# A change to a kernel

A Trainium2 kernel in raw Bass. Each change is traced through the code before it is run; then its result is given, and at the end why.

## The inputs

From the reference program:

~~~python
D_MODEL = 1024
BATCH = 1
SEQ = 512
DEPTH = 2
DEC_BATCH = 1
DEC_SEQ = 64
PAST_LEN = 512
CHUNK = 64
N_A_LAYERS = DEPTH // 2
N_B_LAYERS = DEPTH - N_A_LAYERS
M_HEADS = 8
M_DV = D_MODEL // M_HEADS
M_DK = M_DV // 2
M_IN = 2 * M_HEADS * M_DK + 2 * D_MODEL + 2 * M_HEADS
A_HEADS = 8
A_DH = D_MODEL // (2 * A_HEADS)
N_BUCKETS = 32
MAX_DISTANCE = 128
Q_BLOCK = 128
D_FF = -(-8 * D_MODEL // (3 * 256)) * 256
EPS = 1e-6
NEG_BIG = -1e30
kernel_name = 'yoco_mlstm_diffattn_stream_step'
_drawn_inputs = setup_inputs
def setup_inputs(seed: int = 0) -> dict:
    key = jax.random.key(seed)
    ks = jax.random.split(key, 40)
    def nrm(k, shape, scale):
        return jax.random.normal(k, shape, jnp.float32) * scale
    def gain(k, shape):
        return 1.0 + nrm(k, shape, 0.02)
    fan = D_MODEL ** -0.5
    b_in = nrm(ks[12], (N_A_LAYERS, M_HEADS), 0.1)
    b_f = jnp.linspace(3.0, 6.0, M_HEADS, dtype=jnp.float32)[None, :] + nrm(ks[13], (N_A_LAYERS, M_HEADS), 0.1)
    return {
        'x_prompt': nrm(ks[0], (BATCH, SEQ, D_MODEL), 1.0),
        'x_sample': nrm(ks[1], (DEC_BATCH, DEC_SEQ, D_MODEL), 1.0),
        'c_prompt': nrm(ks[2], (BATCH, D_MODEL), 1.0),
        'c_sample': nrm(ks[3], (DEC_BATCH, D_MODEL), 1.0),
        'state_mlstm_C': nrm(ks[4], (N_A_LAYERS, DEC_BATCH, M_HEADS, M_DK, M_DV), 0.1),
        'state_mlstm_n': nrm(ks[5], (N_A_LAYERS, DEC_BATCH, M_HEADS, M_DK), 0.1),
        'state_mlstm_m': jax.random.uniform(ks[6], (N_A_LAYERS, DEC_BATCH, M_HEADS), jnp.float32, 0.0, 2.0),
        'cache_k': nrm(ks[7], (DEC_BATCH, PAST_LEN, A_HEADS, 2, A_DH), 1.0),
        'cache_v': nrm(ks[8], (DEC_BATCH, PAST_LEN, A_HEADS, 2 * A_DH), 1.0),
        'ada_w': nrm(ks[9], (DEPTH, D_MODEL, 6 * D_MODEL), 0.5 * fan),
        'ada_b': nrm(ks[10], (DEPTH, 6 * D_MODEL), 0.02),
        'norm_g': gain(ks[11], (DEPTH, 2, D_MODEL)),
        'mlstm_w_in': nrm(ks[14], (N_A_LAYERS, D_MODEL, M_IN), fan),
        'mlstm_b_gates': jnp.concatenate([b_in, b_f], axis=-1),
        'mlstm_head_g': gain(ks[15], (N_A_LAYERS, M_HEADS, M_DV)),
        'mlstm_w_out': nrm(ks[16], (N_A_LAYERS, D_MODEL, D_MODEL), fan),
        'kv_norm_g': gain(ks[17], (D_MODEL,)),
        'w_k': nrm(ks[18], (D_MODEL, D_MODEL), fan),
        'w_v': nrm(ks[19], (D_MODEL, D_MODEL), fan),
        'k_norm_g': gain(ks[20], (A_DH,)),
        'attn_w_q': nrm(ks[21], (N_B_LAYERS, D_MODEL, D_MODEL), fan),
        'q_norm_g': gain(ks[22], (N_B_LAYERS, A_DH)),
        'attn_lambda': nrm(ks[23], (N_B_LAYERS, 4, A_DH), 0.1),
        'attn_head_g': gain(ks[24], (N_B_LAYERS, 2 * A_DH)),
        'attn_w_o': nrm(ks[25], (N_B_LAYERS, D_MODEL, D_MODEL), fan),
        'rel_bias': nrm(ks[26], (N_BUCKETS, A_HEADS), 0.5),
        'ffn_w_gate': nrm(ks[27], (DEPTH, D_MODEL, D_FF), fan),
        'ffn_w_up': nrm(ks[28], (DEPTH, D_MODEL, D_FF), fan),
        'ffn_w_down': nrm(ks[29], (DEPTH, D_FF, D_MODEL), D_FF ** -0.5),
    }
def setup_inputs(seed=0):
    import zlib
    import numpy as np
    out = dict(_drawn_inputs(seed))
    spreads = {}
    factors = {'mlstm_head_g': 8.0,
     'kv_norm_g': 2.85,
     'k_norm_g': 2.943,
     'q_norm_g': 8.0,
     'attn_head_g': 99.202,
     'cache_v': 35.438}
    for name, (base, spread) in spreads.items():
        noise = np.random.default_rng([zlib.crc32(name.encode()), seed]).standard_normal(out[name].shape)
        drawn = base * np.exp(spread * noise) if base else spread * noise
        out[name] = __import__('jax').numpy.asarray(drawn.astype(out[name].dtype))
    for name, factor in factors.items():
        out[name] = (out[name] * factor).astype(out[name].dtype)
    return out
~~~

## The kernel

This version passes the check below. Parts that the changes do not touch are left out, as marked.

~~~python
import math
from contextlib import ExitStack
import numpy as np
import concourse.bass as bass
from concourse import mybir
F32 = mybir.dt.float32
F32R = mybir.dt.float32r
ALU = mybir.AluOpType
ACT = mybir.ActivationFunctionType
AX = mybir.AxisListType
P = 128
D = 1024
# ... lines 13 to 18 left out
TT = 5
H = 8
# ... lines 21 to 33 left out
U_AK = U_FFN0 + 2 * FFN_HALF
U_AQ0, U_AV, U_AQ, U_AO = U_AK + 8, U_AK + 10, U_AK + 16, U_AK + 24
U_FFN1 = U_AK + 32
def down_units():
    return [f + hf * FFN_HALF + 2 * FH for f in (U_FFN0, U_FFN1) for hf in range(2)]
def is_down(u):
    return any(d <= u < d + KT for d in down_units())
def stream_index(u):
    d = sum(1 for v in range(u) if is_down(v))
    if is_down(u):
        return d
    moved = 8 if U_AQ0 <= u < U_AV else -2 if U_AV <= u < U_AQ + 2 else 0
    return u - d + moved
ADA_START = 16
ADA_QUADS = 48
C_ID, C_MEAN, C_BLK, C_HEAD, C_OHC, C_CAUSAL, C_SEL2, C_ONE = 0, 128, 256, 384, 512, 576, 704, 768
NCONST = 776
S_NG, S_KVG, S_MHG, S_KG, S_QG, S_AHG, S_BG, S_M0, S_LAM, S_ADAB = 0, 64, 80, 88, 89, 90, 91, 92, 93, 349
NSMALL = S_ADAB + 192
A_IN, A_HN, A_FFN0, A_KV, A_Q, A_O, A_FFN1 = range(7)
BUF = [0, 1, 0, 1, 0, 0, 1]
SHIFT = [0, 0, 1, 0, 1, 0, 1]
# ... lines 56 to 61 stand in the diff
class Steps:
    def __init__(self, eng, sem):
        self.eng, self.sem, self.n, self.turns = eng, sem, 0, 0
    def __call__(self, ins):
        ins.then_inc(self.sem, 1)
        self.n += 1
    def wait(self, but=0):
        self.eng.wait_ge(self.sem, self.turns + (self.n - but))
def loop(eng, count, body, steps=None, per_turn=0):
    if count == 1:
        body(0)
        return
    start = steps.n if steps else 0
    with eng.Fori(0, count) as i:
        if steps:
            steps.turns = i * per_turn
        body(i)
    if steps:
        assert steps.n - start == per_turn, (steps.n - start, per_turn)
        steps.n, steps.turns = start + per_turn * count, 0
def build(nc, x_in, cond, consts, small, oh_line, table, w_stream, w_down, ada_w, c0n_in, kcache, vcache,
          line_dram, y_out, cp_out, cs_out, m_out, k_out, vp_out, vs_out):
    with ExitStack() as ctx:
        sem = lambda name: ctx.enter_context(nc.semaphore(name))
        psum = ctx.enter_context(nc.psum_tensor("psum", [P, 8, 512], F32))
# ... lines 87 to 111 left out
        tmp = new("tmp", [P, 6, T])
# ... lines 113 to 132 left out
        kw = at("kw", [P, TT, H, DK], off + 8 * T * 4)
        vm = at("vm", [P, TT, H, 130], off + (8 * T + TT * H * DK) * 4)
        assert (8 * T + TT * H * (DK + 130)) * 4 <= 2 * FH * T * 4
# ... lines 136 to 154 left out
        v_sb = [at(f"v_sb{nh}", [P, TT, 512], values_at + nh * TT * 512 * 4) for nh in range(2)]
        qn_off = arena + (H * T + TT * D) * 4
# ... lines 157 to 205 left out
        v_tail = sem("v_tail")
# ... lines 207 to 226 left out
        ksq_ready, kms_ready, ky_ready, kz_ready, k_ready = (
            sem(n) for n in ("ksq_ready", "kms_ready", "ky_ready", "kz_ready", "k_ready"))
# ... lines 229 to 264 left out
        ssq, den5, z5, y5, t5, f5 = (tiny[:, c:c + TT] for c in (88, 93, 98, 103, 108, 113))
# ... lines 266 to 273 left out
        rcol = tiny[:, 120:125]
# ... lines 275 to 287 left out
        def wait_evac(eng, u0, i=0):
            if u0 // 2 > 0:
                eng.wait_ge(evac[u0 % 2], i + u0 // 2)
# ... lines 291 to 293 left out
        def _(sp):
# ... lines 295 to 304 left out
            def load_quad(q, parts):
# ... lines 306 to 309 left out
                for j in parts:
                    sp.dma_start(ada_quad[:, j].rearrange("p k c -> p (k c)"), ada_w[ADA_QUADS + 4 * q + j]).then_inc(quad_in, 16)
            def load_pairs(u0, pairs, ada0=None):
                def pair(i):
                    for j in range(2):
                        load_unit(u0 + j, i)
                        if ada0 is not None:
                            load_ada(ada0 + j, i)
# ... lines 318 to 390 left out
            def load_head(h):
# ... lines 392 to 396 left out
                elif h == 1:
                    sp.wait_ge(unit_done, U_AQ + 2)
# ... lines 399 to 406 left out
            for u in range(U_AK, U_AQ + 3):
# ... lines 408 to 419 left out
            for h in range(1, H):
                load_unit(U_AQ + 2 + h) if h < H - 2 else load_out(h - (H - 2))
                load_head(h)
                if h == 1:
                    sp.wait_ge(evac[1], (U_AQ + 2) // 2)
                    sp.wait_ge(v_tail, 4)
                    for nh in range(2):
                        c = slice(512 * nh, 512 * nh + 512)
                        sp.dma_start(vp_out[:, :, c], v_sb[nh][:, 0:4, :]).then_inc(kv_stored, 16)
                        sp.dma_start(vs_out[:, c], v_sb[nh][0:TS, 4, :]).then_inc(kv_stored, 16)
# ... lines 430 to 444 left out
        def _(pool):
            steps = Steps(pool, pool_step)
            def split_unit(u0, i=0, parts=None, used=None):
                s, n = u0 % 2, (FH if is_down(u0) else KT)
                src = raw[:, s, 0:n * P]
                hi, lo = ((parts or w_parts[s])[part][:, 0:n].rearrange("p k c -> p (k c)") for part in range(2))
# ... lines 451 to 453 left out
                elif u0 >= 2 and parts is None:
# ... lines 455 to 472 left out
            split_unit(2, parts=w_q1)
# ... lines 474 to 477 left out
            for h in range(-1, H):
                split_unit(U_AQ + 3 + h)
# ... lines 480 to 533 left out
        def _(pe):
            mm = pe.matmul
            def project(u0, i, parts, nk=KT, shift=0, ready=None, bank=None, k0=0, k1=None, weights=None):
# ... lines 537 to 542 left out
                for k in range(k0, nk if k1 is None else k1):
                    if ready:
                        pe.wait_ge(ready[0], ready[1] + k)
                    for n, (wp, ap) in enumerate(SPLIT3):
                        for half in range(2):
                            n_cols = HT + 2 * (half and shift)
                            last = mm(psum[:, b + half, 0:n_cols], weights[wp][:, k, :],
                                      parts[ap][:, k, half * HT:half * HT + n_cols],
                                      start=(k == 0 and n == 0), stop=(k == nk - 1 and n == 2))
                if k1 is None:
                    last.then_inc(unit_done, 1)
            def matvec(rows, w, done):
                for k in range(KT):
                    for j in range(4):
                        r = slice(32 * j, 32 * j + 32)
                        last = mm(by_unit(rows[r]), cs_col(k), w(k)[:, :, r], start=(k == 0), stop=(k == KT - 1))
                last.then_inc(done, 1)
            def modulate(p):
                for half in range(2):
                    pe.wait_ge(ada_in[half], 16 * (p + 1))
                matvec(pair_rows(p), lambda k: ada_ring[:, :, k, :], ada_mv)
            def modulate_four(q, i=0):
# ... lines 565 to 571 stand in the diff
                        u = u0 + 4 * nh + kp
                        s = u % 2
                        pe.wait_ge(lo_split, u + 1)
                        for kk in range(2):
# ... lines 576 to 590 stand in the diff
                            modulate(ada0 + 2 * nh + kp // 2)
                        if between is not None:
                            between(4 * nh + kp)
            def norm_sums(n):
                pe.wait_ge(acc_done, 8 * n + 8)
                for half in range(2):
                    last = mm(psum[:, 6 + half, 0:HT], mean_sq,
                              tmp[:, 1, half * HT:(half + 1) * HT], start=True, stop=True)
                last.then_inc(ms_ready, 1)
            pe.wait_ge(line_in, 32)
            for half in range(2):
                n = LINE // 2
                mm(psum[0:H, 2 + half, 0:n], tab_sb[:, :], oh_sb[:, half * n:(half + 1) * n],
                   start=True, stop=True).then_inc(line_mm, 1)
            pe.wait_ge(params_ready, 64)
            norm_sums(N_IN)
            def first_step(k):
                if k == 0:
                    pe.wait_ge(line_done, 2)
                for u in range(2):
                    project(u, 0, act[0], ready=(lo_ready[A_IN], 1), k0=k, k1=k + 1 if k < KT - 1 else None)
            def first_pair(g):
# ... lines 613 to 615 left out
                elif g == 2:
# ... lines 617 to 632 left out
            def columns():
                pe.wait_ge(floor_ready, 1)
                for r, c in ((R_A, 0), (R_FLOOR, 40)):
                    for tt in range(TT):
# ... lines 637 to 639 left out
                mm(psum[:, 6, 80:120], one_col[0:H].broadcast_to([H, P]), ends, start=True, stop=True)
                for h in range(H):
                    o, c = DK * (h % 2), 120 + 4 * (h // 2)
                    last = mm(psum[o:o + DK, 6, c:c + 4], ident[0:H, h:h + 1].broadcast_to([H, DK]), wend, start=True, stop=True)
                last.then_inc(acol_mm, 1)
            def turn_keys(tt):
                if tt >= TT:
# ... lines 647 to 658 left out
            project_values(U_V, A_IN, 0, ada0=4, between=turn_keys)
            pe.wait_ge(v_tail, 2)
            pe.wait_ge(vones, 1)
            pe.wait_ge(kw_ready, TT)
# ... lines 663 to 665 left out
            def core_scores(h):
# ... lines 667 to 669 left out
                for j in range(4):
                    mm(psum[:, 2, j * P:(j + 1) * P], k[:, j * P:(j + 1) * P], q[:, j * P:(j + 1) * P], start=True, stop=True)
                mm(psum[0:TS, 3, 0:TS], k[:, TP:T], q[:, TP:T], start=True, stop=True).then_inc(s_ready, 1)
            def core_state(p):
# ... lines 674 to 676 left out
                for j in range(TT):
                    n = P if j < 4 else TS
                    b, c = (3, TS + 129 * j) if j < 3 else (4, P + 129 * (j - 3))
                    for a in range(2):
                        last = mm(psum[a * DK:(a + 1) * DK, b, c:c + 129], kw[0:n, j, 2 * p + a, :], vm[0:n, j, 2 * p + a, 0:129],
                                  start=True, stop=True)
                last.then_inc(state_mm, 1)
            def core_values(h):
# ... lines 685 to 691 left out
                for j in range(TT):
                    n = P if j < 4 else TS
                    if j > 0:
                        mm(out_tile(j), qw[:, p, j * P:j * P + n], c_sb[j - 1][:, a, :] if j < 4 else c0n[:, p, a, :], start=True, stop=False)
                    last = mm(out_tile(j), pbuf[:, h % 2, j * P:j * P + n], vm[:, j, h, 0:129], start=(j == 0), stop=True)
# ... lines 697 to 741 left out
            def out_pair(hf, n):
# ... lines 743 to 745 left out
                def product(j, bank, stop=True):
                    g = 7 * n + j
                    pe.wait_ge(ring_lo, 28 * hf + g + 1)
                    for k in range(MK):
                        for i, (wp, ap) in enumerate(SPLIT3):
                            last = mm(psum[:, bank, 0:HT], w_ring[:, (g + 2) % 4, wp, k, :], mixed(j, ap, k),
                                      start=(k == 0 and i == 0), stop=(stop and k == MK - 1 and i == 2))
                    return last
                def last_tile(j, half, bank, start=False):
                    for i, (wp, ap) in enumerate(SPLIT3):
                        last = mm(psum[:, bank, 0:HT], w_last[j][:, wp, :], hid[ap][:, 2 * MK, half * HT:(half + 1) * HT],
# ... lines 757 to 760 left out
                elif n == 1:
# ... lines 762 to 826 left out
                        project(d + 3, i, hid, nk=FH)
                    loop(pe, KT // 2 - 1, down_pair)
            ffn(U_FFN0, A_FFN0, N_FFN0, 0)
            def head_sums(c0, i=0):
                pe.wait_ge(ksq_ready, i * 2 + (c0 + 1))
                if c0 > 0:
                    pe.wait_ge(ky_ready, i * 2 + c0)
                    pe.wait_ge(kz_ready, i * 2 + c0)
                else:
                    pe.wait_ge(rstd_ready, 3)
                for half in range(2):
                    last = mm(psum[:, 6 + half, 0:HT], cst[:, C_BLK:C_BLK + P], ksq[:, half * HT:(half + 1) * HT],
                              start=True, stop=True)
                last.then_inc(kms_ready, 1)
            def att_scores(g):
                h, qt = divmod(g, 5)
                if qt == 0:
                    pe.wait_ge(stream_in[h % 2], 80 * (h // 2 + 1))
# ... lines 845 to 852 stand in the diff
                    for c in range(2):
                        r = slice(DK * c, DK * c + DK)
                        last = mm(psum[:, b + c, 0:nk], q_sb[r, h % 2, qt * P:(qt + 1) * P], kt_sb[h][r, 0:nk], start=True, stop=True)
                else:
                    for c in range(2):
                        r = slice(DK * c, DK * c + DK)
                        q = q_sb[r, h % 2, TP:T]
                        mm(psum[r, b, 0:HT], q, kc_sb[h % 2][r, 0:HT], start=True, stop=True)
                        mm(psum[r, b + 1, 0:PAST - HT], q, kc_sb[h % 2][r, HT:PAST], start=True, stop=True)
                        last = mm(psum[r, b + 1, PAST - HT:HT], q, kt_sb[h][r, TP:T], start=True, stop=True)
                last.then_inc(sc_mm, 1)
            project(U_AK, 0, act[1], ready=(lo_ready[A_KV], 1))
            pe.wait_ge(ms_read, 2)
            pe.wait_ge(y0_ready, 2)
            pe.wait_ge(mod_ready, 4)
            norm_sums(N_KV)
            for tt in range(TT):
                t0 = min(tt * P, T - P)
                last = mm(psum[:, 4, tt:tt + 1], tmp[:, 1, t0:t0 + P], cst[:, C_MEAN:C_MEAN + 1], start=True, stop=True)
            last.then_inc(ms_ready, 1)
            project(U_AK + 1, 0, act[1])
            head_sums(0)
            def key_pair(i):
                project(U_AK + 2, i, act[1])
                head_sums(1, i)
                project(U_AK + 3, i, act[1])
                head_sums(2, i)
            loop(pe, 3, key_pair)
# ... lines 881 to 889 stand in the diff
                    pe.wait_ge(lo_split, u + 1)
                    if n == 2:
                        pe.wait_ge(kz_ready, H + 2)
                    else:
                        wait_evac(pe, u + 1)
                elif i0 == 24:
                    pe.wait_ge(q_half_read, n - 1)
                for i in range(i0, i1):
                    half, j = divmod(i, 3 * KT)
                    wp, ap = SPLIT3[j % 3]
                    n_cols = HT + 2 * half
                    last = mm(psum[:, 7, 0:n_cols], w_parts[u % 2][wp][:, j // 3, :],
                              act[0][ap][:, j // 3, half * HT:half * HT + n_cols], start=(j == 0), stop=(j == 3 * KT - 1))
                if i1 == 24:
                    last.then_inc(q_half_mm, 1)
                elif i1 == 48:
                    last.then_inc(unit_done, 1)
            def query_sums(n):
                pe.wait_ge(ksq_ready, H + n + 1)
                pe.wait_ge(kz_ready, H + n)
                if n >= 3:
                    pe.wait_ge(oz_ready, n - 2)
                mm(psum[:, 6, :], cst[:, C_BLK:C_BLK + P], ksq[:, 0:TP], start=True, stop=True)
            def query_sums_sample(n, late=False):
                if n >= 2:
                    pe.wait_ge(at_ready, 5 * n - 6 + late)
                mm(psum[:, 4, 384:448], cst[:, C_BLK:C_BLK + P], ksq[:, TP:T], start=True, stop=True).then_inc(kms_ready, 1)
            def att_turn(g):
                h, qt = divmod(g, 5)
# ... lines 919 to 924 stand in the diff
                    pe.wait_ge(o_out, h)
                elif qt == 2 and h >= 1:
                    pe.wait_ge(oz_ready, h)
                p = sc[:, g % 3]
                if qt < 4:
                    for kt in range(qt + 1):
                        last = pe.transpose(psum[:, 4, kt * P:(kt + 1) * P], p[:, kt * P:(kt + 1) * P], ident)
                else:
                    for kt in range(5):
                        n = P if kt < 4 else TS
                        last = mm(psum[0:n, 4, kt * DK:(kt + 1) * DK], p[:, kt * P:kt * P + n], selr[:, h % 2, :],
                                  start=True, stop=True)
                last.then_inc(at_mm, 1)
            def att_values(g):
                h, qt = divmod(g, 5)
                pe.wait_ge(at_ready, g + 1)
                if h >= 1:
                    pe.wait_ge(o_out, h)
                if qt == 4 and h + 2 < H:
                    pe.wait_ge(kz_ready, H + h + 3)
                if qt < 4:
                    for kt in range(qt + 1):
                        last = mm(psum[:, 5, qt * P:(qt + 1) * P], v_sb[h // 4][:, kt, h % 4 * P:(h % 4 + 1) * P],
                                  atr[:, g % 2, kt * P:(kt + 1) * P], start=(kt == 0), stop=(kt == qt))
                else:
                    for kt in range(5):
                        n = P if kt < 4 else TS
                        w = vc_sb[h % 2][:, kt, :] if kt < 4 else v_sb[h // 4][0:TS, 4, h % 4 * P:(h % 4 + 1) * P]
                        last = mm(psum[:, 4, 448:512], w, atr[0:n, g % 2, kt * DK:(kt + 1) * DK], start=(kt == 0), stop=(kt == 4))
                last.then_inc(av_done, 1)
            def att_sums(h):
                pe.wait_ge(osq_ready, h + 1)
                pe.wait_ge(kz_ready, min(2 * H, H + h + 3))
                if h >= 1:
                    pe.wait_ge(oz_ready, h)
                mm(psum[:, 6, :], mean_sq, tmp[:, 0, 0:TP], start=True, stop=True)
            def att_sums_sample(h, late=False):
                pe.wait_ge(o_out, h + 1)
                pe.wait_ge(at_ready, min(5 * H, 5 * h + 6 + late))
                mm(psum[:, 4, 448:512], mean_sq, tmp[:, 0, TP:T], start=True, stop=True).then_inc(oms_ready, 1)
            def out_part(f):
# ... lines 966 to 968 left out
                if f == 0:
                    pe.wait_ge(evac[(U_AQ + 7) % 2], (U_AQ + 7) // 2 + 1)
                    pe.wait_ge(lo_ready[A_O], 4)
                elif n < 3:
                    pe.wait_ge(o_half_read, f)
                elif c == 0:
                    pe.wait_ge(scored, 5 * H)
                for k in range(4):
                    for i, (wp, ap) in enumerate(SPLIT3):
                        last = mm(psum[:, 7 if n < 3 else c, 0:HT], w_parts[u % 2][wp][:, 4 * j + k, :],
                                  head_part(ap, k, half * HT, (half + 1) * HT),
                                  start=(k == 0 and i == 0), stop=(n < 3 and k == 3 and i == 2))
                if c == 3:
                    last.then_inc(unit_done, 1)
                elif n < 3:
                    last.then_inc(o_half_mm, 1)
            def out_tile(n, j, k, bank, start, last_k=False):
                u, part = U_AO + n, OUT_PARTS[n][1]
                for i, (wp, ap) in enumerate(SPLIT3):
                    for half in range(2):
                        last = mm(psum[:, bank + half, 0:HT], w_parts[u % 2][wp][:, 4 * j + k, :],
# ... lines 990 to 996 stand in the diff
                late = p >= H - 2
                if g == 0:
                    query_part(2, 0, 24)
                if g < 5 * H:
                    att_scores(g)
                if p == 0 and s >= 1:
                    if s < 3:
                        query_part(2, 12 * s + 12, 12 * s + 24)
                elif p + 2 < H and p >= 1:
                    query_part(p + 2, *((0, 8), (8, 16), (16, 24), (24, 36), (36, 48))[s])
                if s == 1 and p >= 1 and not late:
                    query_sums(p + 1)
                elif s == 2 and p >= 1:
                    att_values(g - 3)
                elif s == 3 and p >= 1 and not late:
                    att_sums(p - 1)
                if s == 1 and p >= 1 and not late:
                    query_sums_sample(p + 1)
                elif s == 3 and p >= 1 and not late:
# ... lines 1016 to 1023 left out
                elif s == 3 and late:
                    att_sums(p - 1)
                    att_sums_sample(p - 1, late=True)
                if g > 5 * H - 10:
                    out_part(next(parts))
            att_sums(H - 1)
            att_sums_sample(H - 1)
            for f in parts:
# ... lines 1032 to 1041 left out
            for n, banks in ((5, 4), (6, 0), (7, 4)):
                pe.wait_ge(lo_split, U_AO + n + 1)
                for j in range(2):
                    if n != 6:
                        pe.wait_ge(o_x, n - 4 + j)
                    for k in range(4):
                        last = out_tile(n, j, k, banks + 2 * j, n != 6 and k == 0, k == 3)
# ... lines 1049 to 1051 left out
        def _(sa):
# ... lines 1053 to 1066 left out
            def shift_hi(a, c):
                af(act[BUF[a]][0][:, :, T:TW], mod[:, c * KT:(c + 1) * KT, :], ACT.Copy).then_inc(hi_ready[a], 1)
            def scaled_hi(a, scale, m0, i=0):
                m = i * 2 + m0
                for g, c0, c1 in grp:
                    last = af(act[BUF[a]][0][:, m, c0:c1], x[:, m, c0:c1], ACT.Copy, scale=scale(m, g))
# ... lines 1073 to 1086 left out
            for m in range(KT):
                sa.wait_ge(xr_ready, m + 1)
                sa.wait_ge(mod_first, m + 1)
                for g, c0, c1 in grp:
                    last = af(xr[:, m, c0:c1], xr[:, m, c0:c1], ACT.Identity, scale=gain[:, 0, m, g:g + 1], bias=mod[:, m, g:g + 1])
                last.then_inc(xm_ready, 1)
                sa.wait_ge(xm_ready, m + 1)
                af(act[0][0][:, m, 0:T], xr[:, m, :], ACT.Copy).then_inc(hi_ready[A_IN], 1)
# ... lines 1095 to 1100 left out
            steps(af(row(R_T), row(R_T), ACT.Exp, scale=-1.0))
            steps.wait()
            af(row(R_T), row(R_T), ACT.Ln, bias=one_col[0:H]).then_inc(log_ready, 1)
            for m in range(8):
                u = U_Q + m
                sa.wait_ge(unit_done, u + 1)
                af(as2(qk[:, m, :]), halves(2 * (u % 2)), ACT.Copy, scale=1.0 if m < 4 else DK ** -0.5).then_inc(evac[u % 2], 1)
# ... lines 1108 to 1110 left out
                if m == 3:
                    sa.wait_ge(rows_ready, 1)
                    steps(af(row(R_W, P), row(R_W, P), ACT.Exp))
                    af(row(R_FLOOR), row(R_MU), ACT.Exp, scale=-1.0).then_inc(floor_ready, 1)
# ... lines 1115 to 1117 left out
            def mixer_values(nh):
                sa.wait_ge(unit_done, U_V + 4 * nh + 4)
                for tt in (0, 1, 4) if nh == 0 else (4, 0, 1):
                    r = slice(0, P) if tt < 4 else slice(TS, P)
                    n = P if tt < 4 else TS
                    last = af(vm[0:n, tt, 4 * nh:4 * nh + 4, 0:P], psum[r, tt, :].rearrange("p (h e) -> p h e", h=4), ACT.Copy)
                    if tt == 1:
                        last.then_inc(evac[0], 2)
                    elif tt == 4:
                        last.then_inc(v_tail, 1)
            def decay(g):
                sa.wait_ge(dec_masked, g + 1)
                for h in range(4 * g, 4 * g + 4):
                    for j in range(TT):
# ... lines 1132 to 1142 left out
            def core_squares(h):
                sa.wait_ge(den_read, h + 1)
                for j in range(TT):
# ... lines 1146 to 1152 left out
            def core_norm(h):
                sa.wait_ge(f_ready, h + 1)
                for j in range(3):
                    last = af(hn[j], psum[:, 6, 129 * j:129 * j + P], ACT.Copy, scale=f5[:, j:j + 1])
                last.then_inc(hn_act, 1)
            def gated_hi(h):
                sa.wait_ge(vn_ready, h + 1)
                af(act[1][0][:, h, 0:T], hv[:, :], ACT.Copy).then_inc(hi_ready[A_HN], 1)
# ... lines 1161 to 1186 left out
            def feed(u0, norm, feeds, ready=None):
                def pair(i):
                    for j in range(2):
# ... lines 1190 to 1194 left out
                        for a, scale in feeds:
                            scaled_hi(a, scale, j, i)
# ... lines 1197 to 1199 left out
            def hidden(c0, u0):
                def tile(i, first=False):
# ... lines 1202 to 1209 left out
                    af(hid[0][:, i, :], tmp[:, 5, :], ACT.Copy).then_inc(hhi_ready, 1)
                tile(0, first=c0 == 0)
                loop(sa, FH - 1, lambda i: tile(i + 1))
            def ring_part(hf, g):
# ... lines 1214 to 1221 left out
                af(w_ring[:, (g + 2) % 4, 0], w_block(d, name), ACT.Copy).then_inc(ring_hi, 1)
            def hidden_mixed(hf):
                c0, u0 = FH * (2 + hf), U_FFN1 + hf * FFN_HALF
                def tile(i, odd, between=()):
# ... lines 1226 to 1230 left out
                    for g in between:
# ... lines 1232 to 1234 left out
                    af(hid[0][:, i, :], tmp[:, 5 if odd else 1, :], ACT.Copy).then_inc(hhi_ready, 1)
                def two_tiles(i, between=()):
                    tile(i * 2 + 1, True)
                    for m, row_ in enumerate((0, 1)):
                        sa.wait_ge(mix_sum, i * 3 + (3 * MK * hf + 1 + 2 * m))
                        af(mix_hi[:, 2 * m:2 * m + 2, i, :], as2(tmp[:, row_, :]), ACT.Copy).then_inc(mix_hi_ready, 1)
                    tile(i * 2 + 2, False, between)
# ... lines 1242 to 1245 left out
                for g in range(7 * (KT // 2)):
                    n, j = divmod(g, 7)
                    if j == 0:
# ... lines 1249 to 1253 left out
                        af(tmp[:, 0, 0:HT], psum[:, (4, 7)[n % 2], 0:HT], ACT.Copy).then_inc(first_kept, 1)
# ... lines 1255 to 1265 left out
            feed(U_FFN0 + FFN_HALF + 2 * FH, N_KV, [(A_KV, kv_gain), (A_Q, gain_of(2))])
# ... lines 1267 to 1271 left out
                    for g, c0, c1 in grp:
                        steps(af(kq[:, c0:c1], kq[:, c0:c1], ACT.Identity, bias=shift_sb[:, c % 2, g:g + 1]))
                    steps.wait()
                if c >= 1:
                    sa.wait_ge(kms_ready, c)
                af(ksq[:, :], kq, ACT.Square).then_inc(ksq_ready, 1)
            def kq_guess(c):
                sa.wait_ge(kz_ready, c + 1)
                af(tmp[:, 3, :], tmp[:, 2, :], ACT.Abs_reciprocal_sqrt).then_inc(ky_ready, 1)
            norm_guess(N_KV)
            sa.wait_ge(ms_read, N_KV + 2)
            af(ycol, zcol, ACT.Abs_reciprocal_sqrt).then_inc(y0_ready, 1)
            for c in range(H + 2):
                if c >= 1:
                    kq_guess(c - 1)
                kq_square(c, U_AK + c)
            kq_guess(H + 1)
            def att_values_out(nh):
                sa.wait_ge(unit_done, U_AV + 4 * nh + 4)
# ... lines 1291 to 1297 stand in the diff
            sa.wait_ge(rcol_ready, 1)
            att_values_out(0)
            att_values_out(1)
            def query_z(n):
                sa.wait_ge(kms_ready, H + n + 1)
                sa.wait_ge(k_ready, H + n)
                af(zq[:, TP:T], psum[:, 4, 384:448], ACT.Identity, bias=EPSC)
                af(zq[:, 0:TP], psum[:, 6, :], ACT.Identity, bias=EPSC).then_inc(kz_ready, 1)
            def query_guess(n):
                sa.wait_ge(kz_ready, H + n + 1)
                steps(af(yq[:, :], zq[:, :], ACT.Ln))
                steps.wait()
                af(yq[:, :], yq[:, :], ACT.Exp, scale=-0.5).then_inc(ky_ready, 1)
            def att_exp(g):
                h, qt = divmod(g, 5)
                p = sc[:, g % 3]
                sa.wait_ge(scored, g + 1)
                if qt < 4:
                    for c in range(2):
# ... lines 1317 to 1321 left out
            def att_by_key(g):
# ... lines 1323 to 1327 left out
                last = af(atr[:, g % 2, 0:n], psum[:, 4, 0:n], ACT.Copy)
                if qt == 4:
                    last = af(atr[0:TS, g % 2, n:n + DK], psum[0:TS, 4, n:n + DK], ACT.Copy)
                last.then_inc(at_ready, 1)
            def out_sample(h):
# ... lines 1333 to 1335 left out
                af(tmp[:, 5, TP:T], psum[:, 4, 448:512], ACT.Copy)
            def out_prompt(h):
                af(tmp[:, 5, 0:TP], psum[:, 5, :], ACT.Copy).then_inc(o_out, 1)
# ... lines 1339 to 1342 left out
            def z_sample(h):
# ... lines 1344 to 1346 left out
                af(tmp[:, 1, TP:T], psum[:, 4, 448:512], ACT.Identity, bias=EPSC, scale=D / P)
            def z_prompt(h):
                af(tmp[:, 1, 0:TP], psum[:, 6, :], ACT.Identity, bias=EPSC, scale=D / P).then_inc(oz_ready, 1)
            def head_guess(h):
# ... lines 1351 to 1353 left out
                af(tmp[:, 2, :], tmp[:, 2, :], ACT.Exp, scale=-0.5).then_inc(oy_ready, 1)
            def head_hi(h):
                if h == 0:
                    sa.wait_ge(kv_stored, 192)
                elif h == 1:
                    sa.wait_ge(av_done, 20)
                elif h == 4:
                    sa.wait_ge(unit_done, U_AO)
                sa.wait_ge(ov_ready, h + 1)
                af(head_part(0, h), o_place[h][:, :], ACT.Copy, scale=ahg).then_inc(hi_ready[A_O], 1)
            sa.preload_act_table_set("natural_log_exp_and_others")
            hi_at = {(2, 2): 0, (4, 3): 1, (4, 4): 2, (5, 2): 3, (6, 2): 4, (7, 2): 5}
            for g in range(5 * H):
# ... lines 1367 to 1373 left out
                elif s == 2 and out:
                    out_sample(p - 1)
                elif s == 3 and out and not late:
# ... lines 1377 to 1380 left out
                elif s == 3 and late:
                    z_sample(p - 1)
                if s == 0 and p >= 1 and queries:
                    kq_square(H + p + 1, U_AQ + p + 1)
                elif s == 1 and queries:
                    query_guess(p + 1)
                elif s == 2 and out:
                    out_prompt(p - 1)
                elif s == 3 and out:
                    z_prompt(p - 1)
                elif s == 4 and out:
# ... lines 1392 to 1418 left out
        def _(ve):
# ... lines 1420 to 1422 left out
            tt_, ts_, stt = ve.tensor_tensor, ve.tensor_scalar, ve.scalar_tensor_tensor
# ... lines 1424 to 1454 left out
            def norm_rstd(n):
                ve.wait_ge(ms_ready, n + 1 + (n > N_KV))
                ts_(as2(tmp[:, 2, :]), halves(6), EPS, None, ALU.add).then_inc(ms_read, 1)
# ... lines 1458 to 1476 left out
            def scaled_lo(a, scale, m0, i=0):
                m = i * 2 + m0
                ve.wait_ge(hi_ready[a], i * 2 + (m0 + 1 + SHIFT[a]))
                for g, c0, c1 in grp:
                    last = stt(out=act[BUF[a]][1][:, m, c0:c1], in0=x[:, m, c0:c1], scalar=scale(m, g),
# ... lines 1482 to 1486 left out
            def residual(u0, c, norm=None, feeds=()):
                def pair(i):
                    for j in range(2):
# ... lines 1490 to 1498 left out
                        for a, scale in feeds:
                            scaled_lo(a, scale, j, i)
# ... lines 1501 to 1587 left out
            steps(ts_(row(R_NEG), row(R_MU), -1.0, None, ALU.mult))
            steps.wait()
            for j in range(1, 4):
                steps(ts_(row(R_W, j * P, (j + 1) * P), row(R_NEG, j * P, (j + 1) * P), row(R_NEG, j * P - 1, j * P), None, ALU.subtract))
            steps(ts_(row(R_W, TP), row(R_NEG, TP), sml[0:H, S_M0:S_M0 + 1], None, ALU.add))
            steps.wait()
            tt_(row(R_MU), row(R_MU), row(R_B), ALU.add).then_inc(rows_ready, 1)
            def mixer_values(nh):
                ve.wait_ge(unit_done, U_V + 4 * nh + 4)
                for tt in (2, 3) if nh == 0 else (3, 2):
                    last = ve.tensor_copy(vm[:, tt, 4 * nh:4 * nh + 4, 0:P], psum[:, tt, :].rearrange("p (h e) -> p h e", h=4))
# ... lines 1599 to 1604 left out
            steps(ts_(qgs, sml[:, S_QG:S_QG + 1], DK ** -0.5, None, ALU.mult))
            steps(ts_(ahg, sml[:, S_AHG:S_AHG + 1], 1.0 - LAM_INIT, None, ALU.mult))
# ... lines 1607 to 1612 left out
            steps(ts_(ends[:, 4], ident[0:H, 0:H], row(R_NEG, T - 1), None, ALU.mult))
# ... lines 1614 to 1620 left out
            steps(ts_(floor[:, 0:4], f_by_t[:, 0:4], 1e18, None, ALU.min))
            steps(ts_(floor[0:TS, 4], f_by_t[0:TS, 4], 1e18, None, ALU.min))
# ... lines 1623 to 1646 left out
            for tt in range(3, TT):
# ... lines 1648 to 1651 left out
            def core_den(h):
# ... lines 1653 to 1667 left out
                ts_(z5, z5, 1e-36, None, ALU.max).then_inc(z_ready, 1)
# ... lines 1669 to 1671 left out
            def core_norm(h):
                ve.wait_ge(f_ready, h + 1)
                ts_(hn[3], psum[:, 7, 0:P], f5[:, 3:4], None, ALU.mult)
                ts_(hn[4], psum[0:TS, 7, 129:129 + P], f5[0:TS, 4:5], None, ALU.mult).then_inc(hn_dve, 1)
# ... lines 1676 to 1742 left out
            residual(U_FFN0 + FFN_HALF + 2 * FH, GATE_B, N_KV, [(A_KV, kv_gain), (A_Q, gain_of(2))])
            def kq_raw(c, u):
                s = u % 2
                ve.wait_ge(unit_done, u + 1)
                if c >= 2:
                    ve.wait_ge(k_ready, c - 1)
                if c >= H:
                    ve.tensor_copy(shift_sb[:, c % 2, :], psum[:, 2 * s + 1, HT:HT + 2])
                tt_(as2(kf[:, c % 2, :]), halves(2 * s), as2(rstd[:, :]), ALU.mult).then_inc(evac[s], 1)
            def kq_mean(c):
                ve.wait_ge(kms_ready, c + 1)
                if 1 <= c <= H:
                    ve.wait_ge(k_ready, c)
                elif c > H:
                    steps.wait()
                ts_(as2(tmp[:, 2, :]), halves(6), EPS, None, ALU.add).then_inc(kz_ready, 1)
            def kq_finish(c):
                ve.wait_ge(kz_ready, c + 1)
                ve.wait_ge(ky_ready, c + 1)
                root = tmp[:, 0 if c == H else 5, :]
                steps(newton(tmp[:, 3, :], tmp[:, 2, :], tmp[:, 4, :], root))
                if c < H:
                    kq_scale(c, root)
            def kq_scale(c, root):
                steps.wait()
                dst, g = (kt_sb[c][:, :], sml[:, S_KG:S_KG + 1]) if c < H else (q_sb[:, (c - H) % 2, :], qgs)
                stt(out=dst, in0=kf[:, c % 2, :], scalar=g, in1=root, op0=ALU.mult, op1=ALU.mult).then_inc(k_ready, 1)
            def att_score(g):
# ... lines 1771 to 1777 left out
                    ve.wait_ge(at_mm, g - 2)
                if qt < 4:
                    nk = (qt + 1) * P
                    for c in range(2):
                        steps(ve.tensor_tensor_reduce(p[:, c * 512:c * 512 + nk], psum[:, b + c, 0:nk],
                                                      bias_p[h % 2][:, 512 - nk:512], 1.0, -3e38, ALU.add, ALU.max,
                                                      mx[:, g % 3, c:c + 1]))
                    n = 2
                else:
                    steps(ve.tensor_tensor_reduce(as2(p[:, 0:T]), halves(b), as2(bias_s[:, h % 2, :]), 1.0, -3e38,
                                                  ALU.add, ALU.max, mx[:, g % 3, 0:1]))
                    n = 1
                steps.wait()
                ts_(nmx[:, g % 3, 0:n], mx[:, g % 3, 0:n], -1.0, None, ALU.mult).then_inc(scored, 1)
            norm_rstd(N_KV)
            kq_raw(0, U_AK)
            ve.wait_ge(ms_ready, N_KV + 2)
            ts_(zcol, psum[:, 4, 0:TT], EPS, None, ALU.add).then_inc(ms_read, 1)
            ve.wait_ge(ms_read, N_KV + 2)
            ve.wait_ge(y0_ready, N_KV + 2)
            newton(ycol, zcol, tcol, rcol).then_inc(rcol_ready, 1)
            ve.wait_ge(rcol_ready, 1)
            for c in range(1, H + 2):
                kq_mean(c - 1)
                kq_raw(c, U_AK + c)
                kq_finish(c - 1)
            kq_mean(H + 1)
# ... lines 1805 to 1815 stand in the diff
                    ve.wait_ge(k_ready, H + 1)
                tt_(kf[:, n % 2, 0:HT], psum[:, 7, 0:HT], rstd[:, 0:HT], ALU.mult).then_inc(q_half_read, 1)
            def query_second(n):
                u = U_AQ + n
                ve.wait_ge(unit_done, u + 1)
                ve.tensor_copy(shift_sb[:, n % 2, :], psum[:, 7, HT:HT + 2])
                tt_(kf[:, n % 2, HT:T], psum[:, 7, 0:HT], rstd[:, HT:T], ALU.mult).then_inc(evac[u % 2], 1)
            def query_newton(n):
                ve.wait_ge(kz_ready, H + n + 1)
                ve.wait_ge(ky_ready, H + n + 1)
                steps(tt_(tq[:, :], yq[:, :], yq[:, :], ALU.mult))
                steps.wait()
                steps(stt(out=tq[:, :], in0=tq[:, :], scalar=-0.5, in1=zq[:, :], op0=ALU.mult, op1=ALU.mult))
            def query_finish(n):
                steps.wait()
                steps(stt(out=yq[:, :], in0=tq[:, :], scalar=1.5, in1=yq[:, :], op0=ALU.add, op1=ALU.mult))
                steps.wait()
                stt(out=q_sb[:, n % 2, :], in0=kf[:, n % 2, :], scalar=qgs, in1=yq[:, :],
                    op0=ALU.mult, op1=ALU.mult).then_inc(k_ready, 1)
            def att_weight(g):
# ... lines 1836 to 1841 left out
                if qt < 4:
                    nk = (qt + 1) * P
                    steps(ts_(p[:, 512:512 + nk], p[:, 512:512 + nk], r[:, 1:2], LAMC, ALU.mult, ALU.mult))
# ... lines 1845 to 1847 left out
                else:
                    ts_(selr[:, h % 2, :], cst[:, C_SEL2:C_SEL2 + DK], r[:, 0:1], VEC, ALU.mult, ALU.mult).then_inc(weighted, 1)
# ... lines 1850 to 1878 left out
                        last.then_inc(o_x, 1)
                        if m in (4, 5):
                            ve.wait_ge(o_x, m + 1)
                            ve.sem_inc(evac[m - 4], 4)
                    if m > 0:
                        ve.wait_ge(o_x, m)
                        scaled_lo(A_FFN1, gain_of(3), m - 1)
                        acc_tile(N_FFN1, m - 1)
            lo_at = {(2, 4): 0, (5, 0): 1, (5, 1): 2, (6, 0): 3, (7, 0): 4, (7, 4): 5}
            for g in range(5 * H + 1):
                p, s = divmod(g, 5)
                if g < 5 * H:
                    att_score(g)
                if g > 5 * H - 9:
                    part_to_x(g - (5 * H - 8))
                if g >= 1:
                    att_weight(g - 1)
                if s == (2 if p else 0) and p + 2 < H:
# ... lines 1897 to 1903 stand in the diff
                if (p, s) in lo_at:
                    head_lo(lo_at[p, s])
            part_to_x(9)
            part_to_x(10)
            head_lo(H - 2)
            part_to_x(11)
            z, y, t, o = (tmp[:, n, :] for n in (1, 2, 3, 5))
            ve.wait_ge(oy_ready, H)
            ve.wait_ge(oz_ready, H)
            ve.wait_ge(ov_ready, H - 1)
            steps(newton(y, z, t, t))
            steps.wait()
            tt_(o_place[H - 1][:, :], t, o, ALU.mult).then_inc(ov_ready, 1)
            ve.wait_ge(ov_ready, H)
            head_lo(H - 1)
            shift_lo(A_FFN1, LAYER + SH_B)
            acc_clear(4)
            out_residual()
# ... lines 1922 to 1977 left out
            def residual_pairs(hf):
# ... lines 1979 to 1995 left out
                for g in range(7 * (KT // 2)):
# ... lines 1997 to 2009 left out
                    elif j == 3:
# ... lines 2011 to 2014 left out
                    elif j == 4:
                        add(third, b1, own)
                    elif j == 5:
# ... lines 2018 to 2024 left out
                    elif j == 6:
# ... lines 2026 to 2126 left out
~~~

## The check

Each version is built for the chip and then run in the instruction-level simulator with its race detector on. The run must end, and the outputs must be finite and agree with the reference within bounds. A version can fail by a data race, a semaphore race, a deadlock, NaN or inf, wrong values, a read of memory that it has not written, or a refusal by the build. The simulator fills memory that was never written with NaN and refuses most reads of bytes that still belong to an earlier tile.

## Change 1, to the kernel above

~~~diff
--- before.py
+++ after.py
@@ -56,6 +56,7 @@
 N_IN, N_FFN0, N_KV, N_FFN1 = range(4)
 GATE_A, SH_B, GATE_B, LAYER = 2, 3, 5, 6
 SPLIT3 = ((0, 0), (0, 1), (1, 0))
+V_BANKS = ((4, 5, 2, 3, 0), (1, 6, 4, 5, 0))
 OUT_PARTS = ((0, 0), (1, 0), (3, 0), (2, 0), (0, 1), (1, 1), (2, 1), (3, 1))
 PRODUCTS = ("A11", "A12", "A22", "S2", "S1", "S3", "S4")
 SUM_NO = {"S1": 1, "S2": 2, "S3": 3, "S4": 4}
@@ -565,7 +566,7 @@
                 pe.wait_ge(quad_in, i * 64 + 64 * (q + 1))
                 pe.wait_ge(quad_free, i + (q + 1))
                 matvec(quad_rows, lambda k: ada_quad[:, :, k, :], quad_mv)
-            def project_values(u0, a, tails, ada0=None, between=None):
+            def project_values(u0, a, tails, ada0=None, between=None, free=None, banks=(range(TT), range(TT))):
                 parts = act[BUF[a]]
                 for nh in range(2):
                     for kp in range(4):
@@ -576,15 +577,17 @@
                             k = 2 * kp + kk
                             for tt in range(TT):
                                 t0 = min(tt * P, T - P)
-                                if k == 0 and tt == 0:
+                                if k == 0 and free:
+                                    free(nh, tt)
+                                elif k == 0 and tt == 0:
                                     wait_evac(pe, u0 + 4 * nh + (u0 % 2))
-                                if k == 0 and tt == 2:
+                                elif k == 0 and tt == 2:
                                     wait_evac(pe, u0 + 4 * nh + 1 - (u0 % 2))
-                                if k == 0 and tt == 4 and tails + nh > 0:
+                                elif k == 0 and tt == 4 and tails + nh > 0:
                                     pe.wait_ge(v_tail, tails + nh)
                                 for n, (wp, ap) in enumerate(SPLIT3):
                                     w = w_parts[s][wp][:, 4 * kk:4 * kk + 4].rearrange("p k c -> p (k c)")
-                                    last = mm(psum[:, tt, :], parts[ap][:, k, t0:t0 + P], w,
+                                    last = mm(psum[:, banks[nh][tt], :], parts[ap][:, k, t0:t0 + P], w,
                                               start=(k == 0 and n == 0), stop=(k == KT - 1 and n == 2))
                         last.then_inc(unit_done, 1)
                         if ada0 is not None and kp % 2 == 1:
@@ -845,8 +848,10 @@
                     pe.wait_ge(k_ready, H + h + 1)
                 if g >= 2:
                     pe.wait_ge(scored, g - 1)
+                elif g == 0:
+                    wait_evac(pe, U_AV + 4)
                 else:
-                    wait_evac(pe, U_AQ + 2 + g)
+                    pe.wait_ge(v_tail, 4)
                 b = 2 * ((g + 1) % 2)
                 if qt < 4:
                     nk = (qt + 1) * P
@@ -881,9 +886,19 @@
             project(U_AQ0, 0, act[0], shift=1, ready=(lo_ready[A_Q], 2))
             head_sums(H - 1)
             project(U_AQ0 + 1, 0, act[0], shift=1)
-            head_sums(H)
             pe.wait_ge(rcol_ready, 1)
-            project_values(U_AV, A_KV, 2, between=lambda n: head_sums(H + 1) if n == 0 else None)
+            def values_free(nh, tt):
+                if (nh, tt) == (0, 2):
+                    wait_evac(pe, U_AV)
+                elif (nh, tt) == (0, 4):
+                    wait_evac(pe, U_AV + 1)
+                elif (nh, tt) == (1, 1):
+                    pe.wait_ge(kz_ready, H + 2)
+                elif (nh, tt) == (1, 2):
+                    wait_evac(pe, U_AV + 5)
+                elif (nh, tt) == (1, 4):
+                    pe.wait_ge(v_tail, 3)
+            project_values(U_AV, A_KV, 2, between=lambda n: head_sums(H + n) if n < 2 else None, free=values_free, banks=V_BANKS)
             def query_part(n, i0, i1):
                 u = U_AQ + n
                 if i0 == 0:
@@ -919,6 +934,8 @@
                 pe.wait_ge(weighted, g + 1)
                 if g >= 1:
                     pe.wait_ge(at_ready, g)
+                else:
+                    wait_evac(pe, U_AQ + 2)
                 if qt == 0 and h + 1 < H:
                     pe.wait_ge(kz_ready, H + h + 2)
                 elif qt == 1 and h >= 1:
@@ -990,7 +1007,6 @@
                                   head_part(ap, 4 * part + k, half * HT, (half + 1) * HT),
                                   start=(start and i == 0), stop=(last_k and i == 2))
                 return last
-            pe.wait_ge(v_tail, 4)
             parts = iter(range(16))
             for g in range(5 * H + 3):
                 p, s = divmod(g, 5)
@@ -1291,7 +1307,7 @@
                 for tt in (0, 1, 4):
                     r = slice(0, P) if tt < 4 else slice(TS, P)
                     n = P if tt < 4 else TS
-                    last = af(v_sb[nh][0:n, tt, :], psum[r, tt, :], ACT.Copy, scale=rcol[r, tt:tt + 1])
+                    last = af(v_sb[nh][0:n, tt, :], psum[r, V_BANKS[nh][tt], :], ACT.Copy, scale=rcol[r, tt:tt + 1])
                     if tt == 1:
                         last.then_inc(evac[0], 2)
                 last.then_inc(v_tail, 1)
@@ -1805,11 +1821,11 @@
             kq_finish(H + 1)
             for nh in range(2):
                 ve.wait_ge(unit_done, U_AV + 4 * nh + 4)
+                if nh == 1:
+                    kq_scale(H, tmp[:, 0, :])
                 for tt in (2, 3):
-                    last = ts_(v_sb[nh][:, tt, :], psum[:, tt, :], rcol[:, tt:tt + 1], None, ALU.mult)
+                    last = ts_(v_sb[nh][:, tt, :], psum[:, V_BANKS[nh][tt], :], rcol[:, tt:tt + 1], None, ALU.mult)
                 last.then_inc(evac[1], 2)
-            kq_scale(H, tmp[:, 0, :])
-            kq_scale(H + 1, tmp[:, 5, :])
             def query_first(n):
                 ve.wait_ge(q_half_mm, n - 1)
                 if n == 2:
@@ -1897,7 +1913,9 @@
                     query_first(p + 2)
                 elif s == 4 and p + 2 < H:
                     query_second(p + 2)
-                if s == 2 and 1 <= p < H - 1:
+                if g == 2:
+                    kq_scale(H + 1, tmp[:, 5, :])
+                elif s == 2 and 1 <= p < H - 1:
                     query_newton(p + 1)
                 elif s == 3 and 1 <= p < H - 1:
                     query_finish(p + 1)
~~~

### Trace

1. The hunks, in order.
- Adds the table `V_BANKS = ((4,5,2,3,0),(1,6,4,5,0))`, indexed by value half `nh` and token tile `tt`.
- `project_values` gains `free` and `banks`. With `free` given, `free(nh, tt)` replaces the three built-in waits at k == 0.
- The matmul output becomes `psum[:, banks[nh][tt], :]`.
- `att_scores`: g == 0 waits `wait_evac(pe, U_AV + 4)`, g == 1 waits `v_tail` 4.
- PE: `head_sums(H)` before the values is removed. `between` now calls `head_sums(H + n)` for n = 0 and 1, and `values_free` supplies the bank waits.
- `att_turn` at g == 0 adds `wait_evac(pe, U_AQ + 2)`.
- The `v_tail` 4 wait before the attention loop goes.
- ScalarE and VectorE value reads take banks from `V_BANKS`.
- VectorE: `kq_scale(H)` moves between the value halves, and `kq_scale(H + 1)` moves to g == 2.

2. `V_BANKS` is module level, so PE, ScalarE and VectorE all see the same name before first use. All indices are below 8. One [P, 512] fp32 output is exactly one 2 KiB bank, and the Trainium skill's PSUM page allows one matmul output of up to one bank. The default `(range(TT), range(TT))` indexes to tt, so the mixer's `project_values(U_V, ...)` is unchanged: `free` is None, and the `elif` chain keeps its three separate tt cases.

3. Parity of the units. The old `att_scores` for g = 0 used b = 2 and waited `wait_evac(pe, U_AQ + 2)`. Banks 2 and 3 of the values were read by VectorE, which increments `evac[1]`. So U_AQ + 2 is odd, and U_AK, U_AQ0 = U_AK+8 and U_AV = U_AK+10 are odd too. By `kq_raw`, U_AQ0 sits in banks 2,3 (s = 1) and U_AQ0+1 in banks 0,1 (s = 0).

4. Which banks are free for half 0?
- Tile 0 goes to bank 4. Its earlier content there was the column sums, read by `ts_(zcol, psum[:, 4, 0:TT], ...)`, then `newton(...)` increments `rcol_ready`. PE waits `rcol_ready` 1 first, so that read is over.
- Tile 1 goes to bank 5. Its last earlier reader is in left-out lines.
- Tile 2 goes to bank 2 under `wait_evac(pe, U_AV)`: `evac[1]` >= (U_AK+10)//2, which covers odd units up to U_AK+8 = U_AQ0. That is the unit in banks 2,3, so the wait is the right one.
- Tile 4 goes to bank 0 under `wait_evac(pe, U_AV + 1)`: `evac[0]` >= (U_AK+11)/2, which counts even units 0 up to U_AK+9 = U_AQ0+1. That is the unit in banks 0,1, so as protection it is right too.

5. Can these waits be met from where PE stands? `evac[1]` for U_AQ0 comes from `kq_raw(8, U_AK + 8)`. In the VectorE loop at c = 8 the order is `kq_mean(7)`, `kq_raw(8)`, `kq_finish(7)`. `kq_mean(7)` waits `kms_ready` 8. `head_sums(c)` supplies the (c+1)th increment, and `head_sums(H - 1)` is issued before `project(U_AQ0 + 1, ...)`. That wait passes.

6. `evac[0]` for U_AQ0+1 comes from `kq_raw(9, U_AK + 9)` at c = 9. Its turn is `kq_mean(8)`, then `kq_raw(9)`, then `kq_finish(8)`. `kq_mean(8)` begins `ve.wait_ge(kms_ready, c + 1)`, which is `kms_ready` >= 9. The increments so far are `head_sums(0)` giving 1, three trips of `key_pair` with two each giving 7, and `head_sums(7)` giving 8. The ninth is `head_sums(8)` = `head_sums(H)`.

7. Where is `head_sums(H)` now? The diff removes `head_sums(H)` after `project(U_AQ0 + 1, ...)`. The replacement is `between(0)`, called through `between(4 * nh + kp)` at the end of the kp = 0 body, after both kk values. Within kp = 0, kk = 0 the trips run tt = 0, 1, 2, 3, 4 with k = 0, and at tt = 4 `free(0, 4)` is called before the matmul.
So PE stands at `evac[0]` >= (U_AK+11)/2 while `head_sums(8)` lies later in its own queue.

8. Is there another path to that increment? Could `evac[0]` be ahead of its unit count? The old code's tt == 0 wait was `wait_evac(pe, u0 + 4*nh + (u0 % 2))`, the same U_AV + 1, and it guarded bank 0 against the same unit. Had the count run ahead by one, the passing code could have overwritten bank 0 before it was read.
The same exactness shows in `sp.wait_ge(evac[1], (U_AQ + 2) // 2)` before the values are stored. The next producer, `att_values_out`, adds to `evac[0]` only after `unit_done` U_AV + 4, which PE gives later still.
With the opposite parity for U_AK, `wait_evac(U_AV + 1)` would select the other semaphore but still require unit U_AK+9, so the finding does not rest on step 3.

9. Could another engine raise `kms_ready` to 9? Besides `head_sums`, the printed source is `query_sums_sample` on PE, in the attention loop, after the values. ScalarE's `kq_square` waits on `kms_ready` and increments `ksq_ready`, never `kms_ready`. VectorE's queue is strict FIFO by the Trainium skill's TensorE page, and the wait in `kq_mean(8)` sits in front of `kq_raw(9)`. That page's TensorE reorder window pulls only LDWEIGHTS ahead, while matmuls stay in program order, so the `head_sums(8)` matmul cannot pass the tt = 4 one. The cycle closes: PE waits for `kq_raw(9)`, VectorE waits for `head_sums(8)`, and that is behind PE's wait.

10. The remaining places, briefly.
- In half 1, bank 1 has no wait of its own, but `evac[0]` at (0,4) already covers it. Bank 6 waits `kz_ready` H + 2 = 10, given by `kq_mean(9)` after reading `head_sums(9)`, issued at n = 1. Banks 4,5 wait `wait_evac(U_AV + 5)`, even: two increments from `att_values_out(0)` after its tile 1. Bank 0 waits `v_tail` 3.
- Score g = 0 in banks 2,3 waits `wait_evac(U_AV + 4)`, odd, given by VectorE's half-0 read. Score g = 1 in banks 0,1 waits `v_tail` 4, which follows ScalarE's reads of banks 1 and 0.
- `att_turn(0)` writes bank 4 after `evac[1]` for half 1, which VectorE gives after tiles 2,3.
- `kq_scale(H + 1)` at g == 2 precedes head 1's scores, which wait `k_ready` H + 2. The changed `k_ready` order against the query waits lies partly in left-out lines.

11. Weighing. The cycle in steps 6 to 9 depends on no timing: every schedule reaches the tile-4 wait of value half 0 with `kms_ready` at 8 and `head_sums(H)` unissued. All later changed code stands behind it. The forecast is that PE and VectorE stop there, each waiting for the other.

Verdict before the run: it deadlocks (chance of passing: 3 in 100).

### Result

The version deadlocked.

~~~text
DeadlockException: Deadlock detected!
simulate(): machine quiescent with 43 timeline(s) still parked — deadlock:
  core 0 I-12272: parked on SemWait { wait: SyncWait { sync_type: semaphore, id: 202, ant_name: Some("kms_ready"), wait_mode: sem_ge_imm, wait_value: Some(9), wait_reg: None }, receive_overhead_ns: 11 }
  core 0 I-585: parked on SemWait { wait: SyncWait { sync_type: semaphore, id: 136, ant_name: Some("lo_split"), wait_mode: sem_ge_imm, wait_value: Some(106), wait_reg: None }, receive_overhead_ns: 0 }
  core 0 I-5916: parked on SemWait { wait: SyncWait { sync_type: semaphore, id: 138, ant_name: Some("evac0"), wait_mode: sem_ge_imm, wait_value: Some(52), wait_reg: None }, receive_overhead_ns: 29 }
~~~

## Trying a fix

Steps 6 to 9 found this fault. `kms_ready` at 9 is the wait of VectorE's `kq_mean(8)`; `evac0` at 52 is the count of PE's `free(0, 4)`. A repair must issue `head_sums(H)` ahead of that wait; doing so inside `values_free` keeps four value tiles in front of it.

~~~diff
--- before.py
+++ after.py
@@ -892,4 +892,5 @@
                     wait_evac(pe, U_AV)
                 elif (nh, tt) == (0, 4):
+                    head_sums(H)
                     wait_evac(pe, U_AV + 1)
                 elif (nh, tt) == (1, 1):
@@ -899,5 +900,5 @@
                 elif (nh, tt) == (1, 4):
                     pe.wait_ge(v_tail, 3)
-            project_values(U_AV, A_KV, 2, between=lambda n: head_sums(H + n) if n < 2 else None, free=values_free, banks=V_BANKS)
+            project_values(U_AV, A_KV, 2, between=lambda n: head_sums(H + 1) if n == 1 else None, free=values_free, banks=V_BANKS)
             def query_part(n, i0, i1):
                 u = U_AQ + n
~~~

`head_sums(H)` needs only the square of unit U_AQ0 and the guess and read of key 7, none of which waits for a value tile. Its banks 6 and 7 are apart from the four open value groups. `kms_ready` still gets one increment per call, in the same order. The remaining risk is a fault hidden behind the stop: the last reader of bank 5, or the buffers around the moved `kq_scale` calls, lie partly in left-out lines. The printed counts agree, so a pass is more likely. Chance of passing: 77 in 100.

The patched version passed the check.

The run confirms that the patch cures the cycle; it was not run on a chip. It gives up the place of `head_sums(H)` behind the first body: only tiles 0 to 3 at k = 0 now precede it, and tile 4 follows. "A repair must issue `head_sums(H)` ahead of that wait" is too strong: `kq_raw(9)` itself waits for `unit_done` and `k_ready` 8, not `kms_ready`, so VectorE's order could be mended instead, with `kq_raw(9)` ahead of `kq_mean(8)`.

## Why change 1 failed

The deciding rule is the code's wait order, together with the Trainium skill's TensorE page: VectorE's queue is strict FIFO and TensorE's matmuls keep program order. In the passing kernel `head_sums(H)` stood ahead of `project_values`, so no wait of the values could stand in front of it. A chip would hang too (not run).

The trace in hindsight. The forecast was right, and by the real cause; steps 6, 7 and 9 decided it and hold. The `evac0` line of the message also settles the parity of step 3: 52 is (U_AK + 11)//2, which counts even units up to U_AK + 9 = 102, so U_AK is 93, which is odd.

Open points: step 4's earlier readers of bank 5 and step 10's `k_ready` order rest partly on left-out lines. The deadlock does not test them; the patched version keeps both and passed the simulator.

To carry over. When a producing call such as `head_sums(H)` is moved later in one engine's queue, list every wait it now stands behind, and check that none needs an increment that any engine gives, directly or through a chain of waits, only after that call has signalled.
